# A change to a kernel

A Trainium2 kernel in Tile. Each change is traced through the code before it is run; then its result is given, and at the end why.

## The inputs

From the reference program:

~~~python
D_MODEL = 1024
BATCH = 1
SEQ = 512
DEPTH = 1
HEAD_DIM = 64
MOBA_HEADS = 8
MOBA_BLOCK = 256
MOBA_TOPK = 3
DSA_HEADS = 8
DSA_MAX_TOPK = 256
IDX_HEADS = 8
IDX_DIM = 64
N_GROUPS = 4
EXPERTS_PER_GROUP = 8
N_EXPERTS = N_GROUPS * EXPERTS_PER_GROUP
EXPERT_TOPK = 2
EXPERT_FF = 512
DISPATCH_BLOCK = 256
Q_CHUNK = 128
ROPE_THETA = 10000.0
RMS_EPS = 1e-6
NEG = -1e30
MOBA_WIDTH = MOBA_HEADS * HEAD_DIM
DSA_WIDTH = DSA_HEADS * HEAD_DIM
IDX_SCALE = (IDX_HEADS * IDX_DIM) ** -0.5
IN_SIZES = (MOBA_WIDTH,) * 3 + (DSA_WIDTH,) * 3 + (IDX_HEADS * IDX_DIM, IDX_DIM, IDX_HEADS, D_MODEL, D_MODEL)
IN_COLS = sum(IN_SIZES)
SPLIT_POINTS = tuple(int(v) for v in np.cumsum(IN_SIZES)[:-1])
kernel_name = "hybrid_moba_dsa_hier_moe_block"
_drawn_inputs = setup_inputs
def setup_inputs(seed: int = 0) -> dict:
    key = jax.random.key(seed)
    ks = jax.random.split(key, 16)
    nrm = jax.random.normal
    f32 = jnp.float32
    return {
        "x": nrm(ks[0], (BATCH, SEQ, D_MODEL), f32),
        "g_mix": 1.0 + 0.02 * nrm(ks[1], (DEPTH, D_MODEL), f32),
        "w_in": nrm(ks[2], (DEPTH, D_MODEL, IN_COLS), f32) * D_MODEL ** -0.5,
        "w_proj_a": nrm(ks[3], (DEPTH, MOBA_WIDTH, D_MODEL), f32) * MOBA_WIDTH ** -0.5,
        "w_proj_b": nrm(ks[4], (DEPTH, DSA_WIDTH, D_MODEL), f32) * DSA_WIDTH ** -0.5,
        "w_out": nrm(ks[5], (DEPTH, D_MODEL, D_MODEL), f32) * D_MODEL ** -0.5,
        "g_ffn": 1.0 + 0.02 * nrm(ks[6], (DEPTH, D_MODEL), f32),
        "w_group": nrm(ks[7], (DEPTH, D_MODEL, N_GROUPS), f32) * D_MODEL ** -0.5,
        "b_group": 0.01 * nrm(ks[8], (DEPTH, N_GROUPS), f32),
        "w_expert": nrm(ks[9], (DEPTH, D_MODEL, N_EXPERTS), f32) * D_MODEL ** -0.5,
        "b_expert": 0.01 * nrm(ks[10], (DEPTH, N_EXPERTS), f32),
        "w1": nrm(ks[11], (DEPTH, N_EXPERTS, D_MODEL, EXPERT_FF), f32) * D_MODEL ** -0.5,
        "w3": nrm(ks[12], (DEPTH, N_EXPERTS, D_MODEL, EXPERT_FF), f32) * D_MODEL ** -0.5,
        "w2": nrm(ks[13], (DEPTH, N_EXPERTS, EXPERT_FF, D_MODEL), f32) * EXPERT_FF ** -0.5,
        "g_final": 1.0 + 0.02 * nrm(ks[14], (D_MODEL,), f32),
    }
def setup_inputs(seed=0):
    import zlib
    import numpy as np
    out = dict(_drawn_inputs(seed))
    spreads = {}
    factors = {'g_mix': 2.706, 'b_group': 15.181, 'b_expert': 14.289, 'g_final': 8.255, 'g_ffn': 4.466}
    for name, (base, spread) in spreads.items():
        noise = np.random.default_rng([zlib.crc32(name.encode()), seed]).standard_normal(out[name].shape)
        drawn = base * np.exp(spread * noise) if base else spread * noise
        out[name] = __import__('jax').numpy.asarray(drawn.astype(out[name].dtype))
    for name, factor in factors.items():
        out[name] = (out[name] * factor).astype(out[name].dtype)
    return out
~~~

## The kernel

This version passes the check below. Parts that the changes do not touch are left out, as marked.

~~~python
import math
from contextlib import ExitStack
import numpy as np
import concourse.bass as bass
import concourse.tile as tile
from concourse import mybir
from concourse._compat import with_exitstack
F32 = mybir.dt.float32
F32R = mybir.dt.float32r
BF16 = mybir.dt.bfloat16
I32 = mybir.dt.int32
AF = mybir.ActivationFunctionType
ALU = mybir.AluOpType
AX = mybir.AxisListType
PSUM = bass.MemoryType.PSUM
P = 128
T = 512
D = 1024
NT = T // P
NK = D // P
DH = 64
NH = 8
TOPK = 128
NE = 32
NG = 4
EPG = 8
FF = 512
CAP = 64
CW = 256
EPS = 1e-6
NEG = -1e30
DROP = -3e38
BIGPOS = 1048576.0
IDX_SCALE = (8 * 64) ** -0.5
C_COLS = {}
def _const_block():
    parts = []
    def put(name, a):
        first = sum(p.shape[1] for p in parts)
        C_COLS[name] = (first, a.shape[1])
        parts.append(a.astype(np.float32))
# ... lines 42 to 49 left out
def _rope_block():
    inv = np.power(np.float32(10000.0), -np.arange(0, DH, 2, dtype=np.float32) / np.float32(DH))
    ang = np.arange(T, dtype=np.float32)[None, :] * inv.astype(np.float32)[:, None]
    cs = np.tile(np.cos(ang), (4, 1))
    sn = np.tile(np.sin(ang), (4, 1))
    mask = np.zeros((P, T), np.float32)
    mask[:, T - P:] = np.where(np.arange(P)[None, :] <= np.arange(P)[:, None], 0.0, NEG)
    return np.stack([cs, sn, mask], 1).astype(np.float32)
CONST = _const_block()
ROPE = _rope_block()
CHUNKS = ["qi0", "qi1", "va0", "va1", "qa0", "ka0", "qa1", "ka1", "vb0", "vb1", "qb0", "kb0", "qb1", "kb1",
          "ga0", "ga1", "ga2", "ga3", "gb0", "gb1", "gb2", "gb3"]
BASE = {"qa": 0, "ka": 512, "va": 1024, "qb": 1536, "kb": 2048, "vb": 2560, "qi": 3072, "ki": 3584, "wi": 3648,
        "ga": 3656, "gb": 4680}
def _chunk_cols(name):
    base, n = BASE[name[:2]], int(name[2:])
    if name[0] in "qk":
        heads = base + DH * (4 * n + np.arange(4))[:, None] + np.arange(DH // 2)[None, :]
        return np.concatenate([heads.reshape(-1), heads.reshape(-1) + DH // 2])
    return base + CW * n + np.arange(CW)
N_SLOTS = 14
N_MORE = 3
class Slots:
    def __init__(self):
        self.idle, self.held, self.count = [], {}, 0
    def add(self, pool, n, prefix):
        self.idle += [(pool, f"{prefix}{i}") for i in range(n)]
    def get(self, shape, dtype, name):
        assert self.idle, name
        assert math.prod(shape[1:]) <= 2048, (name, shape)
        place = self.idle.pop(0)
        self.count += 1
        t = place[0].tile(shape, dtype, tag=place[1], name=f"{name}_{self.count}")
        self.held[id(t)] = (place, t)
        return t
    def free(self, *tiles):
        for t in tiles:
            self.idle.append(self.held.pop(id(t))[0])
@with_exitstack
def layer_kernel(ctx: ExitStack, tc: tile.TileContext, xT, x, w_ki, w_ch, w_ab, w_out, g_mix, g_ffn, g_ffnk, g_fin, w_r, b_r,
                 w1, w3, w2, const, rope, out):
    nc = tc.nc
    pe, act, dve, pool, sp = nc.tensor, nc.scalar, nc.vector, nc.gpsimd, nc.sync
    cp = ctx.enter_context(tc.tile_pool(name="cp", bufs=1))
    sm = ctx.enter_context(tc.tile_pool(name="sm", bufs=3))
    big = ctx.enter_context(tc.tile_pool(name="big", bufs=1))
    pm = ctx.enter_context(tc.tile_pool(name="pm", bufs=3, space=PSUM))
    pa = ctx.enter_context(tc.tile_pool(name="pa", bufs=2, space=PSUM))
    pt_ = ctx.enter_context(tc.tile_pool(name="pt_", bufs=2, space=PSUM))
    pb = ctx.enter_context(tc.tile_pool(name="pb", bufs=1, space=PSUM))
    S = Slots()
    S.add(big, N_SLOTS, "s")
    temps = {"r": (ctx.enter_context(tc.tile_pool(name="t2r", bufs=1)), 8)}
    ring, mix = ExitStack(), ExitStack()
    rawp = ring.enter_context(tc.tile_pool(name="rawp", bufs=2, side="right"))
    wp = ring.enter_context(tc.tile_pool(name="wp", bufs=2, side="right"))
    c1 = mix.enter_context(tc.tile_pool(name="c1", bufs=1))
    t2p = mix.enter_context(tc.tile_pool(name="t2p", bufs=1))
    temps["e"], temps["p"] = (t2p, 3), (t2p, 4)
    def t2(shape, dtype=F32, name="t2", tag="r"):
        return temps[tag][0].tile(shape, dtype, tag=tag, name=name, bufs=temps[tag][1])
    def small(shape, name, dtype=F32):
        return sm.tile(shape, dtype, tag=name, name=name)
    def bank(name="mm"):
        return pm.tile([P, 512], F32, tag="mm", name=name)
    def split(hi, lo, raw, eng):
        act.copy(hi, raw)
        eng.tensor_tensor(lo, raw, hi.bitcast(F32), ALU.subtract)
    def load_split(src, cols=CW):
        hi, lo = [wp.tile([P, NK, cols], F32R, tag=n, name=n) for n in ("wh", "wl")]
        for a in range(0, NK, 4):
            raw = rawp.tile([P, 4, cols], F32, tag="raw", name="raw")
            sp.dma_start(out=raw, in_=src[:, a:a + 4])
            split(hi[:, a:a + 4], lo[:, a:a + 4], raw, pool if a else dve)
        return hi, lo
    def load_split_half(src):
        both = S.get([P, 2, 4, CW], F32R, "wab")
        raw = rawp.tile([P, 4, CW], F32, tag="raw", name="raw")
        sp.dma_start(out=raw, in_=src)
        split(both[:, 0], both[:, 1], raw, dve)
        return both
    xg = cp.tile([P, NK], F32, name="xg")
    sp.dma_start(out=xg, in_=g_mix)
# ... lines 133 to 138 left out
        sp.dma_start(out=r, in_=xT[:, k])
# ... lines 140 to 143 left out
    cb = cp.tile([P, CONST.shape[1]], F32, name="cb")
    sp.dma_start(out=cb, in_=const)
    def cst(name):
        a, n = C_COLS[name]
        return cb[:, a:a + n]
    ident, ones = cst("ident"), cst("ones")
    rc = c1.tile([P, 4, T], F32, name="rc")
    cosr, sinr, cmask, rbc = rc[:, 0], rc[:, 1], rc[:, 2], rc[:, 3]
    xtok = [S.get([P, 2, D], F32, "xtok") for _ in range(2)]
    ssq = cp.tile([P, NT], F32, name="ssq")
    rstd = cp.tile([P, NT], F32, name="rstd")
    half = cp.tile([P, NT], F32, name="half")
    dve.memset(half, -0.5)
    junk = S.get([P, 2, D], F32, "junk")
    for t in range(NT):
        xt = xtok[t // 2][:, t % 2]
        sp.dma_start(out=xt, in_=x[t * P:(t + 1) * P])
        act.activation(junk[:, t % 2], xt, AF.Square, accum_out=ssq[:, t:t + 1])
    sp.dma_start(out=rc[:, 0:3], in_=rope)
    dve.tensor_scalar(rstd, ssq, 1.0 / D, EPS, ALU.mult, ALU.add)
    pool.tensor_tensor(rstd, rstd, half, ALU.pow)
    def xk(k, part):
        return (xh if part == 0 else xl)[k // 4][:, k % 4]
    def proj_T(w, col, ps, rows=P):
        hi, lo = w
        for k in range(NK):
            a = hi[:, k, col:col + P]
            pe.matmul(ps, a, xk(k, 0), start=k == 0, stop=False)
            pe.matmul(ps, a, xk(k, 1), start=False, stop=False)
            pe.matmul(ps, lo[:, k, col:col + P], xk(k, 0), start=False, stop=k == NK - 1)
    def rope_apply(na, nb, r1, r2, lo_a, lo_b):
        rows = r1.shape[0]
        t = t2([rows, T], name="rt")
        dve.tensor_tensor(r1, na, cosr[lo_a:lo_a + rows], ALU.mult)
        dve.tensor_tensor(t, nb, sinr[lo_b:lo_b + rows], ALU.mult)
        dve.tensor_tensor(r1, r1, t, ALU.subtract)
        u = t2([rows, T], name="ru")
        dve.tensor_tensor(r2, na, sinr[lo_a:lo_a + rows], ALU.mult)
        dve.tensor_tensor(u, nb, cosr[lo_b:lo_b + rows], ALU.mult)
        dve.tensor_tensor(r2, r2, u, ALU.add)
    def split2(r):
        rows = r.shape[0]
        h = t2([rows, T], F32R, "rh")
        l = t2([rows, T], F32R, "rl")
        split(h, l, r, pool)
        return h, l
    def rope_split(pa_, pb_, rows=P, lo_b=0):
        r1, r2 = t2([rows, T], name="r1"), t2([rows, T], name="r2")
        rope_apply(pa_, pb_, r1, r2, 0, lo_b)
        return split2(r1) + split2(r2)
    def two_blocks(w):
        psa, psb = bank(), bank()
        proj_T(w, 0, psa)
        proj_T(w, P, psb)
        return psa, psb
    def q_quad(name, ps=None):
        psa, psb = ps or two_blocks(load_split(w_ch[CHUNKS.index(name)]))
        qs = S.get([P, 4, T], F32R, "q" + name)
        h1, l1, h2, l2 = rope_split(psa, psb)
        for j in range(4):
            src = slice(32 * j, 32 * j + 32)
            h0, l0 = (0, 64) if j % 2 == 0 else (64, 0)
            for a, r in ((h0, h1), (h0 + 32, h2), (l0, l1), (l0 + 32, l2)):
                move(qs[a:a + 32, j], r[src])
        return qs
    def k_quad(name, klo, ofs):
        psa, psb = two_blocks(load_split(w_ch[CHUNKS.index(name)]))
        ks = S.get([P, 4, T], F32R, "k" + name)
        h1, l1, h2, l2 = rope_split(psa, psb)
        for j in range(4):
            src = slice(32 * j, 32 * j + 32)
            for a, r in ((0, h1), (32, h2), (64, h1), (96, h2)):
                move(ks[a:a + 32, j], r[src])
            a = 64 * (j % 2)
            move(klo[a:a + 32, ofs + j // 2], l1[src])
            move(klo[a + 32:a + 64, ofs + j // 2], l2[src])
        return ks
    def v_proj(name):
# ... lines 222 to 233 left out
        return v
    def move(dst, src):
        sp.dma_start(out=dst.bitcast(F32), in_=src.bitcast(F32))
    kst = S.get([P, 4, T], F32R, "kst")
# ... lines 238 to 240 left out
    rps = pb.tile([P, 512], F32, tag="o", name="rps")
# ... lines 242 to 256 left out
    wi = c1.tile([P, NT, NH], F32, name="wi")
    tp = pt_.tile([P, 512], F32, tag="tr", name="tp")
# ... lines 259 to 263 left out
    for i in range(1, NT):
        bias_b[i] = c1.tile([P, (i + 1) * P], F32, name=f"bias{i}")
    def idx_scores(i):
        n = (i + 1) * P
        sc = bias_b[i]
        for h in range(NH):
            qs = qis[h // 4][:, h % 4, i * P:(i + 1) * P]
            a = 64 * (h % 2)
            ps = pa.tile([P, 512], F32, tag="sc", name="ips")
# ... lines 273 to 278 left out
    def topk_steps(i):
        sc = bias_b[i]
        for _ in range(TOPK // 8):
            m8 = small([P, 8], "m8")
            dve.max(m8, sc)
            dve.match_replace(sc, m8, sc, DROP)
            yield
        dve.tensor_scalar(sc, sc, DROP / 2, NEG, ALU.is_gt, ALU.mult)
# ... lines 287 to 289 left out
    def topk_all():
        for i in range(1, NT):
            yield from topk_steps(i)
            yield
    topk = topk_all()
    def side(gen, n):
        for _ in range(n):
            if next(gen, "end") == "end":
                return
    def attend(qs, ks, klo, kofs, v, h0, ops, bias_of, pr):
        for i in range(NT):
# ... lines 301 to 303 left out
            for s in range(2):
                j = 2 * pr + s
                a = 64 * s
                ps = pa.tile([P, 512], F32, tag="sc", name="ps")
# ... lines 308 to 316 left out
                tr = pt_.tile([P, 512], F32, tag="tr", name="tr")
# ... lines 318 to 327 left out
    def causal(i):
        return cmask[:, T - (i + 1) * P:]
    def sparse(i):
        return cmask[:, T - P:] if i == 0 else bias_b[i]
    def attend_quad(quad, v, bias_of, oh, ol):
        qs, ks, klo, kofs, n = quad
        for pr in range(2):
            ops = pb.tile([P, 512], F32, tag="o", name="ops")
            attend(qs, ks, klo, kofs, v, 4 * n, ops, bias_of, pr)
            act.copy(oh[:, 2 * n + pr], ops)
            dve.tensor_tensor(ol[:, 2 * n + pr], ops, oh[:, 2 * n + pr].bitcast(F32), ALU.subtract)
    def quads(name, n, klo):
        return (q_quad(f"q{name}{n}"), k_quad(f"k{name}{n}", klo, 2 * n), klo, 2 * n, n)
# ... lines 341 to 358 left out
    attend_quad(qd2, vb, sparse, *oT["b"])
    def branch(name, half, n):
        wg = load_split(w_ch[CHUNKS.index(f"g{name}{n}")])
        wo = load_split_half(w_ab[half, n])
# ... lines 363 to 383 left out
        for c, g, py in branch("a", 0, n):
# ... lines 385 to 389 left out
        for c, g, py in branch("b", 1, n):
# ... lines 391 to 397 left out
    more = ctx.enter_context(tc.tile_pool(name="more", bufs=1, reuse_waits="tile"))
    S.add(more, N_MORE, "m")
    gff = S.get([P, D], F32, "gff")
    sp.dma_start(out=gff, in_=g_ffn)
    wr = cp.tile([P, NK, NG + NE], F32, name="wr")
    br = cp.tile([P, NG + NE], F32, name="br")
    gfk = cp.tile([P, NK], F32, name="gfk")
    sp.dma_start(out=wr, in_=w_r)
    sp.dma_start(out=br, in_=b_r)
    sp.dma_start(out=gfk, in_=g_ffnk)
    for k in range(NK):
        dve.tensor_scalar(wr[:, k], wr[:, k], gfk[:, k:k + 1], None, ALU.mult)
    x2 = [S.get([P, 2, D], F32, "x2") for _ in range(2)]
    def x2t(t):
        return x2[t // 2][:, t % 2]
    for t in range(NT):
        sp.dma_start(out=x2t(t), in_=x[t * P:(t + 1) * P])
    def x2_chunk(n, w, t):
        hi, lo = w
        ps = bank()[:, :CW]
        sl = slice(t * P, (t + 1) * P)
        for k in range(NK):
            a = mh[k // 4][:, k % 4, sl]
            pe.matmul(ps, a, hi[:, k], start=k == 0, stop=False)
            pe.matmul(ps, a, lo[:, k], start=False, stop=False)
            pe.matmul(ps, ml[k // 4][:, k % 4, sl], hi[:, k], start=False, stop=k == NK - 1)
        o = x2t(t)[:, n * CW:(n + 1) * CW]
        dve.tensor_tensor(o, ps, o, ALU.add)
    def halves():
        for e in range(0, NE, 2):
            for m in range(3):
                for part in range(2):
                    for s in range(2):
                        yield e + s, m, part
    todo = list(halves())
    have = {}
    def fetch(n):
        for _ in range(n):
            if not todo or not S.idle:
                return
            e, m, part = todo.pop(0)
            t = S.get([P, 2048], F32, "we")
            src = (w1, w3, w2)[m][e].rearrange("(p k) f -> p (k f)", p=P)
            sp.dma_start(out=t, in_=src[:, part * 2048:(part + 1) * 2048])
            have[e, m, part] = t
    def spend(e, m, part):
        S.free(have.pop((e, m, part)))
        fetch(1)
    E = cp.tile([P, NT, NE], F32, name="E")
    G = cp.tile([P, NT, NE], F32, name="G")
    pos = cp.tile([P, NT, NE], F32, name="pos")
    ecum = cp.tile([P, NE], F32, name="ecum")
    rs2 = cp.tile([P, NT], F32, name="rs2")
    dve.memset(ecum, 0.0)
    iota = cst("iota")
    h2h = [S.get([P, 2, NK, P], F32R, "h2h") for _ in range(2)]
    h2l = [S.get([P, 2, NK, P], F32R, "h2l") for _ in range(2)]
    def first_max(v, n, tag):
        m = small([P, 1], "m" + tag)
        dve.tensor_reduce(m, v, AX.X, ALU.max)
        o = small([P, n], "o" + tag)
        dve.tensor_scalar(o, v, m, -1024.0, ALU.is_ge, ALU.mult)
        dve.tensor_tensor(o, o, iota[:, :n], ALU.add)
        f = small([P, 1], "f" + tag)
        dve.tensor_reduce(f, o, AX.X, ALU.min)
        dve.tensor_scalar(o, o, f, None, ALU.is_equal)
        return m, o
    def inv_rms(dst, src):
        s1 = small([P, 1], "ss")
        junk = t2([P, D], BF16, name="junk")
        act.activation(junk, src, AF.Square, accum_out=s1)
        dve.tensor_scalar(s1, s1, 1.0 / D, EPS, ALU.mult, ALU.add)
        pool.tensor_tensor(dst, s1, half[:, 0:1], ALU.pow)
    def route(t):
        xt = x2t(t)
        inv_rms(rs2[:, t:t + 1], xt)
        lps = pb.tile([P, 512], F32, tag="o", name="lps")
        for a in range(2):
            tr = pa.tile([P, 512], F32, tag="sc", name="xtr")
# ... lines 477 to 481 left out
            for k in range(4):
                pe.matmul(lps[:NG + NE, :P], wr[:, 4 * a + k], xs[:, k], start=a + k == 0, stop=a + k == 4)
        lt = t2([P, P], name="lt")
        dve.tensor_copy(lt[:NG + NE], lps[:NG + NE, :P])
        lq = pt_.tile([P, 512], F32, tag="tr", name="lq")
        pe.transpose(lq[:, :NG + NE], lt[:NG + NE], ident[:NG + NE, :NG + NE])
        lg = small([P, NG + NE], "lg")
        dve.scalar_tensor_tensor(lg, lq[:, :NG + NE], rs2[:, t:t + 1], br, ALU.mult, ALU.add)
        gm, g1 = first_max(lg[:, :NG], NG, "g")
        d4 = small([P, NG], "d4")
        gs = small([P, 1], "gs")
        dve.tensor_scalar(d4, lg[:, :NG], gm, None, ALU.subtract)
        act.activation(d4, d4, AF.Exp, accum_out=gs)
        dve.tensor_scalar(g1, g1, 1.0, -NEG, ALU.subtract, ALU.mult)
        el = small([P, NG, EPG], "el")
        dve.tensor_tensor(el, lg[:, NG:].rearrange("p (g e) -> p g e", g=NG),
                          g1.unsqueeze(2).to_broadcast([P, NG, EPG]), ALU.add)
        el = el.rearrange("p g e -> p (g e)")
        m1, o1 = first_max(el, NE, "e1")
        dve.scalar_tensor_tensor(el, o1, DROP, el, ALU.mult, ALU.add)
        m2, o2 = first_max(el, NE, "e2")
        e2 = small([P, 1], "e2")
        dve.tensor_tensor(e2, m2, m1, ALU.subtract)
        act.activation(e2, e2, AF.Exp)
        w1_, w2_ = small([P, 1], "w1_"), small([P, 1], "w2_")
        dve.scalar_tensor_tensor(w1_, e2, 1.0, gs, ALU.add, ALU.mult)
        dve.reciprocal(w1_, w1_)
        dve.tensor_tensor(w2_, w1_, e2, ALU.mult)
        dve.tensor_tensor(E[:, t], o1, o2, ALU.add)
        dve.tensor_scalar(G[:, t], o1, w1_, None, ALU.mult)
        dve.scalar_tensor_tensor(G[:, t], o2, w2_, G[:, t], ALU.mult, ALU.add)
        pps = pt_.tile([P, 512], F32, tag="tr", name="pps")
# ... lines 514 to 518 left out
        for a in range(2):
# ... lines 520 to 528 left out
    ordered = ExitStack()
    ordered.enter_context(tc.manual_schedule(engines={mybir.EngineType.SP}))
    ws = [load_split(w_out[n]) for n in range(2)]
    fetch(3)
# ... lines 533 to 537 left out
    ws = ws[2:]
# ... lines 539 to 547 left out
    t2m = ctx.enter_context(tc.tile_pool(name="t2m", bufs=1, side="right", reuse_waits="tile"))
    more2 = ctx.enter_context(tc.tile_pool(name="more2", bufs=1, side="right", reuse_waits="tile"))
    S.add(more2, N_MORE, "n")
    temps["m"] = (t2m, 6)
    cps = pt_.tile([P, 512], F32, tag="tr", name="cps")
    pe.matmul(cps[:, :NE], ones, ecum, start=True, stop=True)
    cmax = cp.tile([P, 1], F32, name="cmax")
    dve.tensor_reduce(cmax, cps[:, :NE], AX.X, ALU.max)
    cint = cp.tile([P, 1], I32, name="cint")
    dve.tensor_copy(cint, cmax)
    slot = cst("slot")
    def one_hot(dst, e, n, nt0, nt, shift=None):
        dve.tensor_tensor(dst, slot.unsqueeze(1).unsqueeze(1).to_broadcast([P, nt, n, CAP]),
                          pos[:, nt0:nt0 + nt, e:e + n].unsqueeze(3).to_broadcast([P, nt, n, CAP]), ALU.is_equal)
    def gather(sel, width):
        xs = S.get([P, NK, width], F32, "xs")
        per = 512 // width
        for a in range(NK // per):
            ps = bank("gps")
            for b in range(per):
                k = a * per + b
                for t in range(NT):
                    o = ps[:, b * width:(b + 1) * width]
                    pe.matmul(o, h2h[t // 2][:, t % 2, k], sel(t), start=t == 0, stop=False)
                    pe.matmul(o, h2l[t // 2][:, t % 2, k], sel(t), start=False, stop=t == NT - 1)
            act.copy(xs[:, a * per:(a + 1) * per], ps.rearrange("p (k s) -> p k s", k=per))
        return xs
    def pair_mlp(xs, first, gate, weights, spent, ne=2):
        rows = CAP * ne
        ps1, ps3 = pa.tile([P, 512], F32, tag="sc", name="h1"), pa.tile([P, 512], F32, tag="sc", name="h3")
        for m, ps in ((0, ps1), (1, ps3)):
            for part in range(2):
                for k in range(4):
                    for s in range(ne):
                        c = first + CAP * s
                        pe.matmul(ps[CAP * s:CAP * s + CAP], xs[:, 4 * part + k, c:c + CAP],
                                  weights(s, m, part)[:, k * FF:(k + 1) * FF], start=part + k == 0,
                                  stop=part + k == 4)
                for s in range(ne):
                    spent(s, m, part)
        a = t2([P, FF], name="silu", tag="m")
        act.activation(a[:rows], ps1[:rows], AF.Silu)
        dve.scalar_tensor_tensor(a[:rows], a[:rows], gate[:rows], ps3[:rows], ALU.mult, ALU.mult)
        tr = pt_.tile([P, 512], F32, tag="tr", name="htr")
        av = a.rearrange("s (p k) -> s p k", k=4)
        for k in range(4):
            pe.transpose(tr[:, k * rows:(k + 1) * rows], av[:rows, :, k], ident[:rows, :rows])
        hT = t2([P, 4, rows], name="hT", tag="m")
        act.copy(hT, tr[:, :4 * rows].rearrange("p (k s) -> p k s", k=4))
        ys = [bank("y0"), bank("y1")]
        for part in range(2):
            for k in range(2):
                for hf in range(2):
                    for s in range(ne):
                        c = k * D + hf * 512
                        pe.matmul(ys[hf][CAP * s:CAP * s + CAP], hT[:, 2 * part + k, CAP * s:CAP * s + CAP],
                                  weights(s, 2, part)[:, c:c + 512], start=part + k == 0, stop=part + k == 2)
            for s in range(ne):
                spent(s, 2, part)
        out_ = []
        for hf in range(2):
            yh, yl = t2([P, 512], F32R, name="yh"), t2([P, 512], F32R, name="yl")
            act.copy(yh[:rows], ys[hf][:rows])
            dve.tensor_tensor(yl[:rows], ys[hf][:rows], yh[:rows].bitcast(F32), ALU.subtract)
            out_.append((yh[:rows], yl[:rows]))
        return out_
    def combine(selT, y):
        rows = selT.shape[0]
        for t in range(NT):
            for hf in range(2):
                ps = bank("cps")
                sl = selT[:, t * P:(t + 1) * P]
                pe.matmul(ps, sl, y[hf][0], start=True, stop=False)
                pe.matmul(ps, sl, y[hf][1], start=False, stop=True)
                o = x2t(t)[:, hf * 512:(hf + 1) * 512]
                dve.tensor_tensor(o, ps, o, ALU.add)
    def transposed(gsel, width):
        tr = pt_.tile([P, 512], F32, tag="tr", name="gtr")
        for t in range(NT):
            pe.transpose(tr[:width, t * P:(t + 1) * P], gsel[:, t], ident)
        selT = t2([P, T], F32R, name="selT", tag="m")
        gate = small([P, 1], "gate")
        dve.tensor_scalar(selT[:width], tr[:width], 0.0, None, ALU.not_equal)
        dve.tensor_reduce(gate[:width], tr[:width], AX.X, ALU.max)
        return selT[:width], gate
    fetch(len(S.idle) - 1)
    for e in range(0, NE, 4):
        sel = [t2([P, 2, 4, CAP], F32R, name="sel") for _ in range(2)]
        for a in range(2):
            one_hot(sel[a], e, 4, 2 * a, 2)
        xs = gather(lambda t: sel[t // 2][:, t % 2].rearrange("p e s -> p (e s)"), 4 * CAP)
        for q in range(2):
            gsel = t2([P, NT, 2, CAP], name="gsel", tag="m")
            for a in range(2):
                dve.tensor_tensor(gsel[:, 2 * a:2 * a + 2], sel[a][:, :, 2 * q:2 * q + 2].bitcast(F32),
                                  G[:, 2 * a:2 * a + 2, e + 2 * q:e + 2 * q + 2].unsqueeze(3).to_broadcast([P, 2, 2, CAP]),
                                  ALU.mult)
            selT, gate = transposed(gsel.rearrange("p t e s -> p t (e s)"), P)
            e0 = e + 2 * q
            y = pair_mlp(xs, 2 * CAP * q, gate, lambda s, m, part: have[e0 + s, m, part],
                         lambda s, m, part: spend(e0 + s, m, part))
            combine(selT, y)
        S.free(xs)
    ordered.close()
    S.free(*[have.pop(k) for k in list(have)])
    rv = nc.values_load(cint[0:1, 0:1], min_val=0, max_val=T)
    with tc.If(rv > CAP):
        ecur = cp.tile([P, 1], F32, name="ecur")
        pe_, ge_ = cp.tile([P, NT], F32, name="pe_"), cp.tile([P, NT], F32, name="ge_")
        oh = cp.tile([P, NE], F32, name="oh")
        tmp = cp.tile([P, NT, NE], F32, name="tmp")
        dve.memset(ecur, 0.0)
        with tc.For_i(0, NE, 1) as ev:
# ... lines 661 to 668 left out
            for m in range(3):
                for part in range(2):
                    wt[m, part] = S.get([P, 2048], F32, "wf")
                    src = (w1, w3, w2)[m].rearrange("e (p k) f -> e p (k f)", p=P)
                    sp.dma_start(out=wt[m, part],
                                 in_=src[bass.ds(ev, 1), :, part * 2048:(part + 1) * 2048].rearrange("e p c -> p (e c)"))
            for r in range(1, T // CAP):
                dve.tensor_scalar(pe_, pe_, float(CAP), None, ALU.subtract)
                sel = t2([P, NT, CAP], F32R, name="fsel")
                dve.tensor_tensor(sel, slot.unsqueeze(1).to_broadcast([P, NT, CAP]),
                                  pe_.unsqueeze(2).to_broadcast([P, NT, CAP]), ALU.is_equal)
                xs = gather(lambda t: sel[:, t], CAP)
                gsel = t2([P, NT, CAP], name="fgsel")
                dve.tensor_tensor(gsel, sel.bitcast(F32), ge_.unsqueeze(2).to_broadcast([P, NT, CAP]), ALU.mult)
                selT, gate = transposed(gsel, CAP)
                y = pair_mlp(xs, 0, gate, lambda s, m, part: wt[m, part], lambda s, m, part: None, ne=1)
                combine(selT, y)
                S.free(xs)
            S.free(*wt.values())
    gfn = S.get([P, D], F32, "gfn")
    sp.dma_start(out=gfn, in_=g_fin)
    for t in range(NT):
        xt = x2t(t)
        r = small([P, 1], "fin")
        inv_rms(r, xt)
        for a in range(2):
            sl = slice(a * 512, (a + 1) * 512)
            o = t2([P, 512], name="fo")
            dve.scalar_tensor_tensor(o, xt[:, sl], r, gfn[:, sl], ALU.mult, ALU.mult)
            sp.dma_start(out=out[t * P:(t + 1) * P, sl], in_=o)
def host_layout(inputs):
    f = {k: np.asarray(v) for k, v in inputs.items()}
    w_in = f["w_in"][0]
    def pk(a, nk):
        return np.ascontiguousarray(a.reshape(nk, P, -1).transpose(1, 0, 2))
    ki = np.zeros((D, P), np.float32)
    ki[:, :DH + NH] = w_in[:, BASE["ki"]:BASE["ki"] + DH + NH]
    ab = np.stack([np.stack([pk(f[n][0][:, c * CW:(c + 1) * CW], 4) for c in range(4)]) for n in ("w_proj_a", "w_proj_b")])
    return {
        "xT": pk(f["x"][0].T, NK), "x": f["x"][0], "w_ki": pk(ki, NK),
        "w_ch": np.stack([pk(w_in[:, _chunk_cols(n)], NK) for n in CHUNKS]),
        "w_ab": ab, "w_out": np.stack([pk(f["w_out"][0][:, c * CW:(c + 1) * CW], NK) for c in range(4)]),
        "g_mix": np.ascontiguousarray(f["g_mix"][0].reshape(NK, P).T),
        "g_ffnk": np.ascontiguousarray(f["g_ffn"][0].reshape(NK, P).T),
        "g_ffn": np.broadcast_to(f["g_ffn"][0], (P, D)).copy(), "g_fin": np.broadcast_to(f["g_final"], (P, D)).copy(),
        "w_r": pk(np.concatenate([f["w_group"][0], f["w_expert"][0]], 1), NK),
        "b_r": np.broadcast_to(np.concatenate([f["b_group"][0], f["b_expert"][0]])[None], (P, 36)).copy(),
        "w1": f["w1"][0], "w3": f["w3"][0], "w2": f["w2"][0], "const": CONST, "rope": ROPE,
    }
ORDER = ["xT", "x", "w_ki", "w_ch", "w_ab", "w_out", "g_mix", "g_ffn", "g_ffnk", "g_fin", "w_r", "b_r", "w1", "w3", "w2", "const",
         "rope"]
def kernel(**inputs):
# ... lines 721 to 727 left out
    for name in ORDER:
        a = laid[name]
        arrays[f"in_{name}_dram"] = a
        args.append(nc.dram_tensor(f"in_{name}_dram", a.shape, _mybir.dt.from_np(a.dtype), kind="ExternalInput").ap())
    args.append(nc.dram_tensor("out_0_dram", (T, D), F32, kind="ExternalOutput").ap())
# ... lines 733 to 737 left out
~~~

## The check

Each version is built for the chip and then run in the instruction-level simulator with its race detector on. The run must end, and the outputs must be finite and agree with the reference within bounds. A version can fail by a data race, a semaphore race, a deadlock, NaN or inf, wrong values, a read of memory that it has not written, or a refusal by the build. The simulator fills memory that was never written with NaN and refuses most reads of bytes that still belong to an earlier tile. Tile gives a tile its slot at its first write; tiles of one tag take their slots in the order in which the code first writes them, while other ready work may be reordered; a deadlock over slots is found when the kernel is built.

## Change 1, to the kernel above

~~~diff
--- before.py
+++ after.py
@@ -9,6 +9,7 @@
 F32R = mybir.dt.float32r
 BF16 = mybir.dt.bfloat16
 I32 = mybir.dt.int32
+U32 = mybir.dt.uint32
 AF = mybir.ActivationFunctionType
 ALU = mybir.AluOpType
 AX = mybir.AxisListType
@@ -24,6 +25,7 @@
 NE = 32
 NG = 4
 EPG = 8
+NL = 40
 FF = 512
 CAP = 64
 CW = 256
@@ -397,21 +399,24 @@
     mix.close()
     more = ctx.enter_context(tc.tile_pool(name="more", bufs=1, reuse_waits="tile"))
     S.add(more, N_MORE, "m")
-    gff = S.get([P, D], F32, "gff")
-    sp.dma_start(out=gff, in_=g_ffn)
-    wr = cp.tile([P, NK, NG + NE], F32, name="wr")
-    br = cp.tile([P, NG + NE], F32, name="br")
+    ordered = ExitStack()
+    ordered.enter_context(tc.manual_schedule(engines={mybir.EngineType.SP}))
+    ws = [load_split(w_out[n]) for n in range(2)]
+    x2 = [S.get([P, 2, D], F32, "x2") for _ in range(2)]
+    def x2t(t):
+        return x2[t // 2][:, t % 2]
+    for t in range(NT):
+        sp.dma_start(out=x2t(t), in_=x[t * P:(t + 1) * P])
+    wr = cp.tile([P, NK, NL], F32, name="wr")
+    br = cp.tile([P, NL], F32, name="br")
     gfk = cp.tile([P, NK], F32, name="gfk")
     sp.dma_start(out=wr, in_=w_r)
     sp.dma_start(out=br, in_=b_r)
     sp.dma_start(out=gfk, in_=g_ffnk)
     for k in range(NK):
         dve.tensor_scalar(wr[:, k], wr[:, k], gfk[:, k:k + 1], None, ALU.mult)
-    x2 = [S.get([P, 2, D], F32, "x2") for _ in range(2)]
-    def x2t(t):
-        return x2[t // 2][:, t % 2]
-    for t in range(NT):
-        sp.dma_start(out=x2t(t), in_=x[t * P:(t + 1) * P])
+    gff = S.get([P, D], F32, "gff")
+    sp.dma_start(out=gff, in_=g_ffn)
     def x2_chunk(n, w, t):
         hi, lo = w
         ps = bank()[:, :CW]
@@ -431,14 +436,20 @@
                         yield e + s, m, part
     todo = list(halves())
     have = {}
+    def load_half(dst, src, part, by_columns=False):
+        if by_columns:
+            src = src.rearrange("(p k) f -> p k f", p=P)[:, :, part * 512:(part + 1) * 512]
+            sp.dma_start(out=dst.rearrange("p (k f) -> p k f", k=4), in_=src)
+        else:
+            src = src.rearrange("(p k) f -> p (k f)", p=P)
+            sp.dma_start(out=dst, in_=src[:, part * 2048:(part + 1) * 2048])
     def fetch(n):
         for _ in range(n):
             if not todo or not S.idle:
                 return
             e, m, part = todo.pop(0)
             t = S.get([P, 2048], F32, "we")
-            src = (w1, w3, w2)[m][e].rearrange("(p k) f -> p (k f)", p=P)
-            sp.dma_start(out=t, in_=src[:, part * 2048:(part + 1) * 2048])
+            load_half(t, (w1, w3, w2)[m][e], part, m == 2 and e >= NE - 2)
             have[e, m, part] = t
     def spend(e, m, part):
         S.free(have.pop((e, m, part)))
@@ -452,16 +463,6 @@
     iota = cst("iota")
     h2h = [S.get([P, 2, NK, P], F32R, "h2h") for _ in range(2)]
     h2l = [S.get([P, 2, NK, P], F32R, "h2l") for _ in range(2)]
-    def first_max(v, n, tag):
-        m = small([P, 1], "m" + tag)
-        dve.tensor_reduce(m, v, AX.X, ALU.max)
-        o = small([P, n], "o" + tag)
-        dve.tensor_scalar(o, v, m, -1024.0, ALU.is_ge, ALU.mult)
-        dve.tensor_tensor(o, o, iota[:, :n], ALU.add)
-        f = small([P, 1], "f" + tag)
-        dve.tensor_reduce(f, o, AX.X, ALU.min)
-        dve.tensor_scalar(o, o, f, None, ALU.is_equal)
-        return m, o
     def inv_rms(dst, src):
         s1 = small([P, 1], "ss")
         junk = t2([P, D], BF16, name="junk")
@@ -480,42 +481,48 @@
             xs = t2([P, 4, P], name="xs")
             act.copy(xs, tr.rearrange("p (k q) -> p k q", k=4))
             for k in range(4):
-                pe.matmul(lps[:NG + NE, :P], wr[:, 4 * a + k], xs[:, k], start=a + k == 0, stop=a + k == 4)
+                pe.matmul(lps[:NL, :P], wr[:, 4 * a + k], xs[:, k], start=a + k == 0, stop=a + k == 4)
         lt = t2([P, P], name="lt")
-        dve.tensor_copy(lt[:NG + NE], lps[:NG + NE, :P])
+        dve.tensor_copy(lt[:NL], lps[:NL, :P])
         lq = pt_.tile([P, 512], F32, tag="tr", name="lq")
-        pe.transpose(lq[:, :NG + NE], lt[:NG + NE], ident[:NG + NE, :NG + NE])
-        lg = small([P, NG + NE], "lg")
-        dve.scalar_tensor_tensor(lg, lq[:, :NG + NE], rs2[:, t:t + 1], br, ALU.mult, ALU.add)
-        gm, g1 = first_max(lg[:, :NG], NG, "g")
-        d4 = small([P, NG], "d4")
-        gs = small([P, 1], "gs")
-        dve.tensor_scalar(d4, lg[:, :NG], gm, None, ALU.subtract)
-        act.activation(d4, d4, AF.Exp, accum_out=gs)
-        dve.tensor_scalar(g1, g1, 1.0, -NEG, ALU.subtract, ALU.mult)
+        pe.transpose(lq[:, :NL], lt[:NL], ident[:NL, :NL])
+        lg = small([P, NL], "lg")
+        dve.scalar_tensor_tensor(lg, lq[:, :NL], rs2[:, t:t + 1], br, ALU.mult, ALU.add)
+        gv, gi = small([P, 8], "gv"), small([P, 8], "gi", U32)
+        dve.max(gv, lg[:, :8])
+        dve.max_index(gi, gv, lg[:, :8])
+        pen = small([P, NG], "pen")
+        dve.tensor_scalar(pen, iota[:, :NG], gi[:, 0:1], NEG, ALU.not_equal, ALU.mult)
         el = small([P, NG, EPG], "el")
-        dve.tensor_tensor(el, lg[:, NG:].rearrange("p (g e) -> p g e", g=NG),
-                          g1.unsqueeze(2).to_broadcast([P, NG, EPG]), ALU.add)
+        dve.tensor_tensor(el, lg[:, 8:].rearrange("p (g e) -> p g e", g=NG),
+                          pen.unsqueeze(2).to_broadcast([P, NG, EPG]), ALU.add)
         el = el.rearrange("p g e -> p (g e)")
-        m1, o1 = first_max(el, NE, "e1")
-        dve.scalar_tensor_tensor(el, o1, DROP, el, ALU.mult, ALU.add)
-        m2, o2 = first_max(el, NE, "e2")
-        e2 = small([P, 1], "e2")
-        dve.tensor_tensor(e2, m2, m1, ALU.subtract)
-        act.activation(e2, e2, AF.Exp)
-        w1_, w2_ = small([P, 1], "w1_"), small([P, 1], "w2_")
-        dve.scalar_tensor_tensor(w1_, e2, 1.0, gs, ALU.add, ALU.mult)
-        dve.reciprocal(w1_, w1_)
-        dve.tensor_tensor(w2_, w1_, e2, ALU.mult)
-        dve.tensor_tensor(E[:, t], o1, o2, ALU.add)
-        dve.tensor_scalar(G[:, t], o1, w1_, None, ALU.mult)
-        dve.scalar_tensor_tensor(G[:, t], o2, w2_, G[:, t], ALU.mult, ALU.add)
+        ev_, ei = small([P, 8], "ev"), small([P, 8], "ei", U32)
+        dve.max(ev_, el)
+        dve.max_index(ei, ev_, el)
+        o1 = small([P, NE], "o1")
+        dve.tensor_scalar(o1, iota, ei[:, 0:1], None, ALU.is_equal)
+        dve.scalar_tensor_tensor(E[:, t], iota, ei[:, 1:2], o1, ALU.is_equal, ALU.add)
         pps = pt_.tile([P, 512], F32, tag="tr", name="pps")
         pe.matmul(pps[:, :NE], cst("tri"), E[:, t], start=True, stop=t == 0)
         if t > 0:
             pe.matmul(pps[:, :NE], ones, ecum, start=False, stop=True)
         dve.scalar_tensor_tensor(pos[:, t], E[:, t], -BIGPOS, pps[:, :NE], ALU.mult, ALU.add)
         dve.tensor_tensor(ecum, ecum, E[:, t], ALU.add)
+        d4, gs = small([P, NG], "d4"), small([P, 1], "gs")
+        dve.tensor_scalar(d4, lg[:, :NG], gv[:, 0:1], None, ALU.subtract)
+        act.activation(d4, d4, AF.Exp, accum_out=gs)
+        e2 = small([P, 1], "e2")
+        dve.tensor_tensor(e2, ev_[:, 1:2], ev_[:, 0:1], ALU.subtract)
+        act.activation(e2, e2, AF.Exp)
+        g1, g2 = small([P, 1], "g1"), small([P, 1], "g2")
+        dve.scalar_tensor_tensor(g1, e2, 1.0, gs, ALU.add, ALU.mult)
+        dve.reciprocal(g1, g1)
+        dve.tensor_tensor(g2, g1, e2, ALU.mult)
+        o2, ef = small([P, NE], "o2"), small([P, 1], "ef")
+        dve.tensor_copy(ef, ei[:, 1:2])
+        dve.tensor_scalar(o2, iota, ef, g2, ALU.is_equal, ALU.mult)
+        dve.scalar_tensor_tensor(G[:, t], o1, g1, o2, ALU.mult, ALU.add)
         for a in range(2):
             hn = t2([P, 512], name="hn")
             sl = slice(a * 512, (a + 1) * 512)
@@ -526,10 +533,7 @@
             lo = h2l[t // 2][:, t % 2, :, q].rearrange("p k q -> p q k")
             act.copy(ho, hv)
             dve.tensor_tensor(lo, hv, ho.bitcast(F32), ALU.subtract)
-    ordered = ExitStack()
-    ordered.enter_context(tc.manual_schedule(engines={mybir.EngineType.SP}))
-    ws = [load_split(w_out[n]) for n in range(2)]
-    fetch(3)
+    fetch(2)
     for n in range(2):
         for t in range(NT):
             x2_chunk(n, ws[n], t)
@@ -549,6 +553,8 @@
     more2 = ctx.enter_context(tc.tile_pool(name="more2", bufs=1, side="right", reuse_waits="tile"))
     S.add(more2, N_MORE, "n")
     temps["m"] = (t2m, 6)
+    gfn = t2m.tile([P, D], F32, name="gfn")
+    sp.dma_start(out=gfn, in_=g_fin)
     cps = pt_.tile([P, 512], F32, tag="tr", name="cps")
     pe.matmul(cps[:, :NE], ones, ecum, start=True, stop=True)
     cmax = cp.tile([P, 1], F32, name="cmax")
@@ -556,23 +562,21 @@
     cint = cp.tile([P, 1], I32, name="cint")
     dve.tensor_copy(cint, cmax)
     slot = cst("slot")
-    def one_hot(dst, e, n, nt0, nt, shift=None):
+    def one_hot(dst, e, n, nt0, nt):
         dve.tensor_tensor(dst, slot.unsqueeze(1).unsqueeze(1).to_broadcast([P, nt, n, CAP]),
                           pos[:, nt0:nt0 + nt, e:e + n].unsqueeze(3).to_broadcast([P, nt, n, CAP]), ALU.is_equal)
-    def gather(sel, width):
-        xs = S.get([P, NK, width], F32, "xs")
+    def gather(xs, sel, width):
         per = 512 // width
         for a in range(NK // per):
             ps = bank("gps")
-            for b in range(per):
-                k = a * per + b
-                for t in range(NT):
+            for t in range(NT):
+                for b in range(per):
+                    k = a * per + b
                     o = ps[:, b * width:(b + 1) * width]
-                    pe.matmul(o, h2h[t // 2][:, t % 2, k], sel(t), start=t == 0, stop=False)
-                    pe.matmul(o, h2l[t // 2][:, t % 2, k], sel(t), start=False, stop=t == NT - 1)
+                    pe.matmul(o, h2h[t // 2][:, t % 2, k], sel(t), start=t + b == 0, stop=False, skip_group_check=True)
+                    pe.matmul(o, h2l[t // 2][:, t % 2, k], sel(t), start=False, stop=t == NT - 1, skip_group_check=True)
             act.copy(xs[:, a * per:(a + 1) * per], ps.rearrange("p (k s) -> p k s", k=per))
-        return xs
-    def pair_mlp(xs, first, gate, weights, spent, ne=2):
+    def mlp_up(xs, first, gate, weights, spent, ne=2):
         rows = CAP * ne
         ps1, ps3 = pa.tile([P, 512], F32, tag="sc", name="h1"), pa.tile([P, 512], F32, tag="sc", name="h3")
         for m, ps in ((0, ps1), (1, ps3)):
@@ -594,6 +598,13 @@
             pe.transpose(tr[:, k * rows:(k + 1) * rows], av[:rows, :, k], ident[:rows, :rows])
         hT = t2([P, 4, rows], name="hT", tag="m")
         act.copy(hT, tr[:, :4 * rows].rearrange("p (k s) -> p k s", k=4))
+        return hT
+    def y_split(ps, rows):
+        yh, yl = t2([P, 512], F32R, name="yh"), t2([P, 512], F32R, name="yl")
+        split(yh[:rows], yl[:rows], ps[:rows], dve)
+        return yh[:rows], yl[:rows]
+    def mlp_down(hT, weights, spent, ne=2):
+        rows = CAP * ne
         ys = [bank("y0"), bank("y1")]
         for part in range(2):
             for k in range(2):
@@ -604,23 +615,15 @@
                                   weights(s, 2, part)[:, c:c + 512], start=part + k == 0, stop=part + k == 2)
             for s in range(ne):
                 spent(s, 2, part)
-        out_ = []
-        for hf in range(2):
-            yh, yl = t2([P, 512], F32R, name="yh"), t2([P, 512], F32R, name="yl")
-            act.copy(yh[:rows], ys[hf][:rows])
-            dve.tensor_tensor(yl[:rows], ys[hf][:rows], yh[:rows].bitcast(F32), ALU.subtract)
-            out_.append((yh[:rows], yl[:rows]))
-        return out_
-    def combine(selT, y):
-        rows = selT.shape[0]
+        return [y_split(ps, rows) for ps in ys]
+    def combine(selT, y, hf):
         for t in range(NT):
-            for hf in range(2):
-                ps = bank("cps")
-                sl = selT[:, t * P:(t + 1) * P]
-                pe.matmul(ps, sl, y[hf][0], start=True, stop=False)
-                pe.matmul(ps, sl, y[hf][1], start=False, stop=True)
-                o = x2t(t)[:, hf * 512:(hf + 1) * 512]
-                dve.tensor_tensor(o, ps, o, ALU.add)
+            ps = bank("cps")
+            sl = selT[:, t * P:(t + 1) * P]
+            pe.matmul(ps, sl, y[0], start=True, stop=False)
+            pe.matmul(ps, sl, y[1], start=False, stop=True)
+            o = x2t(t)[:, hf * 512:(hf + 1) * 512]
+            dve.tensor_tensor(o, ps, o, ALU.add)
     def transposed(gsel, width):
         tr = pt_.tile([P, 512], F32, tag="tr", name="gtr")
         for t in range(NT):
@@ -630,28 +633,7 @@
         dve.tensor_scalar(selT[:width], tr[:width], 0.0, None, ALU.not_equal)
         dve.tensor_reduce(gate[:width], tr[:width], AX.X, ALU.max)
         return selT[:width], gate
-    fetch(len(S.idle) - 1)
-    for e in range(0, NE, 4):
-        sel = [t2([P, 2, 4, CAP], F32R, name="sel") for _ in range(2)]
-        for a in range(2):
-            one_hot(sel[a], e, 4, 2 * a, 2)
-        xs = gather(lambda t: sel[t // 2][:, t % 2].rearrange("p e s -> p (e s)"), 4 * CAP)
-        for q in range(2):
-            gsel = t2([P, NT, 2, CAP], name="gsel", tag="m")
-            for a in range(2):
-                dve.tensor_tensor(gsel[:, 2 * a:2 * a + 2], sel[a][:, :, 2 * q:2 * q + 2].bitcast(F32),
-                                  G[:, 2 * a:2 * a + 2, e + 2 * q:e + 2 * q + 2].unsqueeze(3).to_broadcast([P, 2, 2, CAP]),
-                                  ALU.mult)
-            selT, gate = transposed(gsel.rearrange("p t e s -> p t (e s)"), P)
-            e0 = e + 2 * q
-            y = pair_mlp(xs, 2 * CAP * q, gate, lambda s, m, part: have[e0 + s, m, part],
-                         lambda s, m, part: spend(e0 + s, m, part))
-            combine(selT, y)
-        S.free(xs)
-    ordered.close()
-    S.free(*[have.pop(k) for k in list(have)])
-    rv = nc.values_load(cint[0:1, 0:1], min_val=0, max_val=T)
-    with tc.If(rv > CAP):
+    def rest_of_tokens():
         ecur = cp.tile([P, 1], F32, name="ecur")
         pe_, ge_ = cp.tile([P, NT], F32, name="pe_"), cp.tile([P, NT], F32, name="ge_")
         oh = cp.tile([P, NE], F32, name="oh")
@@ -666,35 +648,86 @@
             dve.tensor_reduce(ge_, tmp, AX.X, ALU.add)
             dve.tensor_scalar(ecur, ecur, 1.0, None, ALU.add)
             wt = {}
-            for m in range(3):
-                for part in range(2):
+            def weights(s, m, part):
+                if (m, part) not in wt:
                     wt[m, part] = S.get([P, 2048], F32, "wf")
                     src = (w1, w3, w2)[m].rearrange("e (p k) f -> e p (k f)", p=P)
-                    sp.dma_start(out=wt[m, part],
-                                 in_=src[bass.ds(ev, 1), :, part * 2048:(part + 1) * 2048].rearrange("e p c -> p (e c)"))
+                    sp.dma_start(out=wt[m, part], in_=src[bass.ds(ev, 1), :, part * 2048:(part + 1) * 2048].rearrange(
+                        "e p c -> p (e c)"))
+                return wt[m, part]
+            def spent(s, m, part):
+                S.free(wt.pop((m, part)))
             for r in range(1, T // CAP):
                 dve.tensor_scalar(pe_, pe_, float(CAP), None, ALU.subtract)
                 sel = t2([P, NT, CAP], F32R, name="fsel")
                 dve.tensor_tensor(sel, slot.unsqueeze(1).to_broadcast([P, NT, CAP]),
                                   pe_.unsqueeze(2).to_broadcast([P, NT, CAP]), ALU.is_equal)
-                xs = gather(lambda t: sel[:, t], CAP)
-                gsel = t2([P, NT, CAP], name="fgsel")
+                xs = t2([P, NK, CAP], name="fxs", tag="m")
+                gather(xs, lambda t: sel[:, t], CAP)
+                gsel = t2([P, NT, CAP], name="fgsel", tag="m")
                 dve.tensor_tensor(gsel, sel.bitcast(F32), ge_.unsqueeze(2).to_broadcast([P, NT, CAP]), ALU.mult)
                 selT, gate = transposed(gsel, CAP)
-                y = pair_mlp(xs, 0, gate, lambda s, m, part: wt[m, part], lambda s, m, part: None, ne=1)
-                combine(selT, y)
-                S.free(xs)
-            S.free(*wt.values())
-    gfn = S.get([P, D], F32, "gfn")
-    sp.dma_start(out=gfn, in_=g_fin)
+                hT = mlp_up(xs, 0, gate, weights, spent, ne=1)
+                for hf, y in enumerate(mlp_down(hT, weights, spent, ne=1)):
+                    combine(selT, y, hf)
+    rv = None
+    fetch(len(S.idle) - 1)
+    xs = None
+    for pr in range(NE // 2):
+        e0, q = 2 * pr, pr % 2
+        def prepare(e):
+            sel = [t2([P, 2, 4, CAP], F32R, name="sel") for _ in range(2)]
+            for a in range(2):
+                one_hot(sel[a], e, 4, 2 * a, 2)
+            xs = S.get([P, NK, 4 * CAP], F32, "xs")
+            gather(xs, lambda t: sel[t // 2][:, t % 2].rearrange("p e s -> p (e s)"), 4 * CAP)
+            return sel, xs
+        if pr == 0:
+            sel, xs = prepare(0)
+        if pr == NE // 2 - 1:
+            ordered.close()
+            rv = nc.values_load(cint[0:1, 0:1], min_val=0, max_val=T)
+            with tc.If(rv > CAP):
+                rest_of_tokens()
+        gsel = t2([P, NT, 2, CAP], name="gsel", tag="m")
+        for a in range(2):
+            dve.tensor_tensor(gsel[:, 2 * a:2 * a + 2], sel[a][:, :, 2 * q:2 * q + 2].bitcast(F32),
+                              G[:, 2 * a:2 * a + 2, e0:e0 + 2].unsqueeze(3).to_broadcast([P, 2, 2, CAP]), ALU.mult)
+        selT, gate = transposed(gsel.rearrange("p t e s -> p t (e s)"), P)
+        def weights(s, m, part):
+            return have[e0 + s, m, part]
+        def spent(s, m, part):
+            spend(e0 + s, m, part)
+        hT = mlp_up(xs, 2 * CAP * q, gate, weights, spent)
+        if q == 1 and pr < NE // 2 - 1:
+            S.free(xs)
+            sel, xs = prepare(e0 + 2)
+        if pr < NE // 2 - 1:
+            for hf, y in enumerate(mlp_down(hT, weights, spent)):
+                combine(selT, y, hf)
+    part_sum = [[small([P, 1], f"ps{hf}{t}") for t in range(NT)] for hf in range(2)]
+    for hf in range(2):
+        ps = bank("y")
+        for k in range(4):
+            for s in range(2):
+                pe.matmul(ps[CAP * s:CAP * s + CAP], hT[:, k, CAP * s:CAP * s + CAP],
+                          weights(s, 2, hf)[:, k * 512:(k + 1) * 512], start=k == 0, stop=k == 3)
+        for s in range(2):
+            spent(s, 2, hf)
+        combine(selT, y_split(ps, P), hf)
+        for t in range(NT):
+            junk = t2([P, 512], name="junk")
+            act.activation(junk, x2t(t)[:, hf * 512:(hf + 1) * 512], AF.Square, accum_out=part_sum[hf][t])
+            if hf == 0:
+                dve.tensor_scalar(part_sum[0][t], part_sum[0][t], 1.0 / D, EPS, ALU.mult, ALU.add)
     for t in range(NT):
-        xt = x2t(t)
         r = small([P, 1], "fin")
-        inv_rms(r, xt)
+        dve.scalar_tensor_tensor(r, part_sum[1][t], 1.0 / D, part_sum[0][t], ALU.mult, ALU.add)
+        pool.tensor_tensor(r, r, half[:, 0:1], ALU.pow)
         for a in range(2):
             sl = slice(a * 512, (a + 1) * 512)
             o = t2([P, 512], name="fo")
-            dve.scalar_tensor_tensor(o, xt[:, sl], r, gfn[:, sl], ALU.mult, ALU.mult)
+            dve.scalar_tensor_tensor(o, x2t(t)[:, sl], r, gfn[:, sl], ALU.mult, ALU.mult)
             sp.dma_start(out=out[t * P:(t + 1) * P, sl], in_=o)
 def host_layout(inputs):
     f = {k: np.asarray(v) for k, v in inputs.items()}
@@ -711,8 +744,9 @@
         "g_mix": np.ascontiguousarray(f["g_mix"][0].reshape(NK, P).T),
         "g_ffnk": np.ascontiguousarray(f["g_ffn"][0].reshape(NK, P).T),
         "g_ffn": np.broadcast_to(f["g_ffn"][0], (P, D)).copy(), "g_fin": np.broadcast_to(f["g_final"], (P, D)).copy(),
-        "w_r": pk(np.concatenate([f["w_group"][0], f["w_expert"][0]], 1), NK),
-        "b_r": np.broadcast_to(np.concatenate([f["b_group"][0], f["b_expert"][0]])[None], (P, 36)).copy(),
+        "w_r": pk(np.concatenate([f["w_group"][0], np.zeros((D, 4), np.float32), f["w_expert"][0]], 1), NK),
+        "b_r": np.broadcast_to(np.concatenate([f["b_group"][0], np.full(4, NEG, np.float32), f["b_expert"][0]]),
+                               (P, NL)).copy(),
         "w1": f["w1"][0], "w3": f["w3"][0], "w2": f["w2"][0], "const": CONST, "rope": ROPE,
     }
 ORDER = ["xT", "x", "w_ki", "w_ch", "w_ab", "w_out", "g_mix", "g_ffn", "g_ffnk", "g_fin", "w_r", "b_r", "w1", "w3", "w2", "const",
~~~

### Trace

**Step 1. The hunks in order.**
- Constants: `U32` and `NL = 40` are added.
- After `mix.close()`: the SP `manual_schedule` opens earlier. SP order becomes two `w_out` loads, x2, `wr`, `br`, `gfk`, `gff`.
- `load_half`: w2 of experts 30 and 31 is cut by columns.
- `route`: `first_max` gives way to `dve.max`/`max_index` with U32 tiles, logits are 40 wide, and gates come after `pos`.
- `fetch(3)` becomes `fetch(2)`.
- `gfn` moves to pool `t2m`.
- `gather`: the destination is passed in, t is outside b, and start is set once per bank.
- `pair_mlp` becomes `mlp_up`, `y_split`, `mlp_down`; `combine` takes one `hf`.
- The fallback becomes `rest_of_tokens`, run before pair 15, with weights reloaded per round.
- The expert loop prepares the next four experts before `mlp_down`. The last pair works by output half with `part_sum`.
- Host: `w_r` and `b_r` are padded.

**Step 2. SP order.** Could an in-order SP queue block itself? `load_split(w_out[n])` needs raw and wp slots last used by the branches. The x2 DMAs need S slots of earlier work. Neither waits on a later SP transfer. `gfn` reuses the ring's space and waits for readers of `w_out`; those weights stand earlier on SP. The callers in 533-537 and 539-547 are left out. The printed order shows no cycle.

**Step 3. Router shapes.** `w_r` has 4+4+32 = 40 columns, matching `wr [P, NK, NL]`. The pads are zero weights with bias -1e30, so `lg[:, 4:8]` is finite and loses. `lg[:, 8:]` has 32 columns for `(g e)`. The transpose uses `ident[:40, :40]`, and `lt[:40]` is written in full.

**Step 4. Maxima.** `dve.max(gv, lg[:, :8])` has 8 inputs and 8 outputs. Duplicate pads affect only places 4 to 7, while only 0 is read. In `el` the chosen group has 8 real values and the rest lie near -1e30, so `ev_[:, 0:2]` are real. `pen = (iota != gi) * NEG` is zero for the winner.

Does `iota` start at 0? The old `first_max` did not depend on its base, and `_const_block` is left out. The name, and a printed `ecur` that counts from 0 beside `oh [P, NE]`, fit base 0. This stays a small open risk.

**Step 5. Integer scalars.** `gi[:, 0:1]` is a uint32 pointer scalar. The Trainium skill's page on DVE scalar operands states that such a scalar may have its own dtype and is converted, while two in one instruction must share one. The only instruction with two uses `ef` and `g2`, both F32; `dve.tensor_copy(ef, ei[:, 1:2])` makes the former. Gates: g1 = 1/((e2+1)·gs), g2 = g1·e2, `G = o1*g1 + o2`, as before.

**Step 6. Gather bits.** Width 256 gives per = 2. In order: t=0,b=0 start; its low part accumulates; t=0,b=1 has start False. Does b=1 add to stale data? The skill's PSUM page says the first matmul clears the whole 2 KiB bank over the written quadrants. M is 128, so all four are cleared. Columns 256-511 therefore overwrite first, then add at low and t=1..3. No later start reopens the bank. Width 64 gives per = 8 and one bank, with the same result.

**Step 7. S slots.** There are 14+3+3 = 20. With x2 (2), h2h (2), h2l (2), and mh, ml and gff returned in left-out lines, 14 remain. The later `fetch(len(S.idle) - 1)` makes 13 held, and xs takes the last. Each spend frees one and fetches one. A middle trip, pr=7: `S.free(xs)` then `S.get` takes that same slot, with no fetch between.

At pr=15, 180 halves are spent and all 192 fetched, so `have` holds 12: 2+4+1+12 = 19, one idle. The fallback takes one half, frees it by `S.free(wt.pop((m, part)))`, then takes the next. One slot suffices. It would fail only if a left-out line kept one more slot; nothing printed shows that.

**Step 8. Temp slots.** Tag r has 8. `sel` of pr=13 lives until pr=15, across 4+4 y tiles and the fallback. Is that a deadlock? Were slots strictly rotated, the ninth tile would wait on `sel`. The scheduler takes slots from a free pool at release, so 6 stay usable. The y tiles need 4, and a fallback round needs 5 (`fsel` plus four). Tag m: `fxs`, `fgsel`, `selT`, `silu`, `hT` are 5 of 6, each 2 KiB.

**Step 9. Space.** Right side: the ring was 2·4096 + 4·8192 = 40960 bytes. `t2m` is 6·2048+4096 = 16384 and `more2` 24576, exactly 40960. Left, before `mix.close()`: big 114688, t2r 16384, c1 about 12928, t2p about 14336 at 2 KiB a slot. With the ring the sum is 199296. cp comes to about 6016 and sm about 3936, giving 209248 against about 212,800. The change adds roughly 0.8 KiB (wr 128, br 16, sm net about 672). Hidden tiles keep this an estimate, but it closes within the limit.

**Step 10. Fallback early.** `rest_of_tokens` adds to x2 and reads h2, `pos` and `G`. Pair 15's `sel` and `xs` were made at pr=13, and additions commute. `ordered.close()` precedes it, and the DMAs for experts 30 and 31 were emitted before the If. `cint` is written before the expert loop.

**Step 11. Last pair.** `load_half` with part = hf gives `[P, 4, 512]`, columns hf·512. Partition p, index k is row 4p+k, matching `av = (p k)` and `hT[:, k]`. Each s starts at k=0 on its own 64 partitions, meaning separate quadrants. `e0` is still 30. The e ≥ 30 test gives column halves only to this pair. `mlp_down` is skipped there, so no row-cut reader meets them.

**Step 12. Final norm.** The square of half 0 follows the last combine into half 0, and likewise half 1. ps0/D+EPS plus ps1/D gives the former value. All eight `part_sum` tags differ. `gfn` is loaded in full before its reads, and `y_split` fills exactly `[:rows]`.

**Step 13. Forecast.** No certain fault was found. Two risks rest on left-out lines: the single idle slot at pair 15 and the base of `iota`. The riskiest new access is the unstarted matmul into the shared gather bank, closed by `start=t + b == 0` with t outermost. The version is expected to pass.

Verdict before the run: it passes the check (chance of passing: 77 in 100).

### Result

The version deadlocked.

~~~text
DeadlockException: Deadlock detected!
Tile fsel_7482 (needed by I-7456, BassTileConditionalBlock from kernel.py::690) is waiting for a slot of tag 'r' of pool 't2r' (bufs=8); only 2 of that tag's slots are held (by sel_7162, sel_7163), but this control-flow block can't start until as many are free as its body uses.
If the tiles on a line above must be live at the same time, raise bufs= for their tag or give some of them another tag.
  line 767, in kernel: with _tile.TileContext(nc, schedule_with_timeline_sim=True) as tc:
~~~

## Trying a fix

The message says that the conditional block cannot start: it needs more free slots of tag 'r' (bufs=8) than are left while sel_7162 and sel_7163 hold 2. One traced loop trip makes seven rounds of `fsel`, two `yh` and two `yl`, 35 tiles, so the block evidently claims more than the six free. Step 8 counted only the five of one round. Pair 13's `prepare(28)` makes `sel`; pair 15's `gsel` reads it, and `gsel` is a tile of tag 'm', first written in the code after the body's tiles of that tag, so `sel` is released only behind the block that waits for it. Moving the `If` before pair 15 set this off. No `sel` may live across the block. Building `gsel` early would instead hold tag 'm'; a new tag needs 4 KiB. Remaking `sel` from `pos` after the block needs neither.

~~~diff
--- before.py
+++ after.py
@@ -690,4 +690,7 @@
             with tc.If(rv > CAP):
                 rest_of_tokens()
+            sel = [t2([P, 2, 4, CAP], F32R, name="sel") for _ in range(2)]
+            for a in range(2):
+                one_hot(sel[a], e0 - 2, 4, 2 * a, 2)
         gsel = t2([P, NT, 2, CAP], name="gsel", tag="m")
         for a in range(2):
~~~

Pair 14's `gsel` becomes the last reader of the old `sel`, so all eight 'r' slots can be released before the block. The new pair is first written after the body's tiles of that tag. `e0 - 2` is 28, and pair 15 still takes columns 2 and 3, experts 30 and 31. No tag or byte is added. The left-out lines likely only read `pos`. What remains is a numeric or race fault that the deadlock hid; a pass is likelier. Chance of passing: 80 in 100.

The patched version passed the check.

The run confirms that with `sel` remade after the block the build orders and the outputs agree; the patched version was not run on a chip. The cycle itself is gone, so the patch cures the fault for the check. It gives up sharing one `sel` between pairs 14 and 15: two `one_hot` calls repeat. "No `sel` may live across the block" is too wide: it holds for a `sel` of tag `r` at 8 slots, and the message itself offers a larger `bufs=` or another tag. That `pos` is only read rests on left-out lines.

## Why change 1 failed

The rule comes from the message: a control-flow block "can't start until as many are free as its body uses". A tile held across the block lowers the number of free slots of its tag. If too few are left and the tile's last reader is itself held behind the block, as `gsel` is here by the order of first writes in tag 'm', neither can go first. Only the refusal of six free slots is shown; that the body's need is all 8 is likely. The earlier passing kernel opened the `If` after the whole expert loop, when every `sel` had been read.

On a chip. The build stops while the instructions are being ordered, so no program exists and nothing reaches a chip.

The trace in hindsight. Step 8 failed. It met the right two tiles, then closed with "so 6 stay usable" and "a fallback round needs 5 (`fsel` plus four)". This assumed that the block takes slots one at a time, like straight-line code, and it counted one round of seven. The rules for Tile say that an `If` schedules everything inside as a discrete unit. That should have turned the question to what must be free before the block starts. That the block waits for its whole need of a tag before it starts is stated only by the message.

Step 10 named the same lifetime ("made at pr=13") but tested only data, not slots. Step 13 then listed two risks on left-out lines and dropped the one on printed lines. The patched version leaves the slot count of step 7 and the byte sums of step 9 as they were, and it passed.

To carry over. When an `If` or loop block stands between a tile's write and its last read, list each tag the block's body uses and subtract the slots held across it by tiles that the body does not use. Compare what is left with the need of the whole body, all unrolled rounds included, and not with the peak of one round. The tiles of a body share slots, so that need is never more than the tag's `bufs`: here 35 tiles of tag `r` passed with 8 slots.
